# A change to a kernel

A Trainium2 kernel in raw Bass. Each change is traced through the code before it is run; then its result is given, and at the end why.

## The inputs

From the reference program:

~~~python
D_MODEL = 1024
BATCH = 1
SEQ = 256
DEPTH = 1
CHUNK = 64
D_RNN = 1280
H_RNN = 16
RNN_BLOCK = D_RNN // H_RNN
CONV_A = 4
LRU_C = 8.0
H_ATT = 16
HEAD_DIM = 64
D_ATT = H_ATT * HEAD_DIM
Q_BLOCK = 128
D_FF = 3 * D_MODEL
CONV_F = 3
N_BRANCH = 2
D_IN = 2 * D_RNN + 3 * D_ATT + H_ATT + N_BRANCH * D_MODEL
RMS_EPS = 1e-6
DEPTH_2 = 2
N_MIXERS = 2
N_A_LAYERS = (DEPTH_2 + 1) // 2
N_B_LAYERS = DEPTH_2 // 2
HGRN_EXPAND = 128
HGRN_HEADS = D_MODEL // HGRN_EXPAND
HGRN_FDIM = HGRN_HEADS * HGRN_EXPAND
HGRN_IDIM = D_MODEL // HGRN_HEADS
HGRN_CHUNK = 64
ATTN_HEADS = 8
ATTN_HEAD_DIM = D_MODEL // ATTN_HEADS
MOBA_BLOCK = 256
MOBA_TOPK = 3
MOBA_QCHUNK = 32
REL_BUCKETS = 32
REL_MAX_DISTANCE = 1024
D_FF_2 = -(-(8 * D_MODEL) // (3 * 256)) * 256
_drawn_inputs = setup_inputs
def setup_inputs(seed=0):
    out = dict(first_inputs(seed))
    for name, value in second_inputs(seed + 1).items():
        if name != "x":
            out[name + "_2"] = value
    return out
def setup_inputs(seed=0):
    import zlib
    import numpy as np
    out = dict(_drawn_inputs(seed))
    spreads = {}
    factors = {'b_rg_a': 8.0,
     'b_rg_x': 8.0,
     'b_merge': 8.0,
     'conv_f_b': 5.976,
     'norm_mix_2': 6.742,
     'norm_ffn_2': 4.567,
     'hgrn_lb_logits_2': 8.0,
     'hgrn_out_norm_2': 8.0,
     'final_norm_2': 2.832}
    for name, (base, spread) in spreads.items():
        noise = np.random.default_rng([zlib.crc32(name.encode()), seed]).standard_normal(out[name].shape)
        drawn = base * np.exp(spread * noise) if base else spread * noise
        out[name] = __import__('jax').numpy.asarray(drawn.astype(out[name].dtype))
    for name, factor in factors.items():
        out[name] = (out[name] * factor).astype(out[name].dtype)
    return out
~~~

## The kernel

This version passes the check below. Parts that the changes do not touch are left out, as marked.

~~~python
from contextlib import ExitStack
import concourse.bass as bass
from concourse import mybir
F32 = mybir.dt.float32
F32R = mybir.dt.float32r
I32 = mybir.dt.int32
ACT = mybir.ActivationFunctionType
ALU = mybir.AluOpType
AX = mybir.AxisListType
P = 128
S = 256
D = 1024
C = D // P
D_RNN = 1280
R = D_RNN // P
RNN_BLOCK = 80
H_FOX, DH_FOX = 16, 64
H_MOBA, DH_MOBA = 8, 128
BUCKETS = 32
F1 = 3 * D // P
F2 = 2816 // P
# ... lines 22 to 27 stand in the diff
HI_AHEAD, LO_AHEAD = 4, 3
PHASES = [("xa", R, R), ("v", C, C), ("gates", 8, 0), ("ga", R, R), ("qk", 2 * C, 2 * C), ("sa", C, C), ("sb", C, C),
          ("pa", R, C), ("pb", C, C), ("wo", C, C), ("up", 2 * F1, 2 * F1), ("down", F1, C),
          ("hf", C, C), ("hq", C, C), ("hi", C, C), ("hg", C, C), ("ho", C, C),
          ("up1", 2 * F2, 2 * F2), ("down1", 24, C), ("mv", C, C), ("mqk", 2 * C, 2 * C), ("mo", C, C),
          ("up2", 2 * F2, 2 * F2), ("down2", 24, C)]
PART, TILE = {}, {}
_p = _t = 0
for _name, _parts, _tiles in PHASES:
    PART[_name], TILE[_name] = _p, _t
# ... lines 38 to 49 left out
LEVELS = 8
UNITS = 82
def build(nc, stream, par_d, x_d, wf_d, table_d, onehot_d, ident_d, mask_d, lmask_d, out_d):
    scr = nc.dram_tensor("bias_rows", [H_MOBA, P, EXT], F32, kind="Internal")
    row = nc.dram_tensor("bias_row", [H_MOBA, EXT], F32, kind="Internal")
    with ExitStack() as ctx:
        def sb(name, shape, dt=F32):
            return ctx.enter_context(nc.sbuf_tensor(name, shape, dt))
        def sem(name):
            return ctx.enter_context(nc.semaphore(name))
        raw = sb("raw", [P, RING, BLK * P])
        w_hi = sb("w_hi", [P, RING, BLK * P], F32R)
        w_lo = sb("w_lo", [P, RING, BLK * P], F32R)
        h_hi = sb("h_hi", [P, C, S], F32R)
        h_lo = sb("h_lo", [P, C, S], F32R)
        u_hi = sb("u_hi", [P, F1, S], F32R)
# ... lines 66 to 72 stand in the diff
        wf = sb("wf", [P, C * H_FOX])
        att_s = sb("att_s", [P, 2, EXT])
        att_pt = sb("att_pt", [P, 2, EXT])
        stat_s = sb("att_stat", [P, 2, 8])
        ncum = sb("ncum", [H_FOX, S])
        cum_t = sb("cum_t", [P, 2, H_FOX])
        bank = [ctx.enter_context(nc.psum_tensor(f"bank{i}", [P, 512], F32)) for i in range(8)]
        def flat(ap):
            return ap.rearrange("p u t -> p (u t)")
        X = F[:, 52:60, :]
        RSTD = F[:, 81, :]
        SQT, ACC, SQL = F[:, 24, :], F[:, 25, :], F[:, 26, :]
        M = F[:, 12:20, :]
        SQ, HT = F[:, 60:68, :], F[:, 32:40, :]
# ... lines 87 to 92 left out
        WF_HI, WF_LO = (u[:, 2 * R + 2, 0:C * H_FOX] for u in (u_hi, u_lo))
        CUM_TWO, EYE_R = u_hi[:, 2 * R, :], u_hi[:, 2 * R + 1, 0:H_FOX]
        CUM_HI, CUM_LO = u_hi[0:H_FOX, 2 * R, :], u_hi[32:32 + H_FOX, 2 * R, :]
        SGA, SGB = F[:, 44:52, :], F[:, 52:60, :]
        RG, IG, ASQ = F[:, 60:70, :], F[:, 70:80, :], F[:, 48:50, :]
        PRA, PRB = F[:, 70:78, :], F[:, 0:8, :]
        UB, YB, GB, PB, GR = F[:, 0:4, :], F[:, 4:8, :], F[:, 8:10, :], F[:, 10:12, :], F[:, 0:2, :]
        FG, CUM, KK, QS = F[:, 0:8, :], F[:, 8:16, :], F[:, 16:24, :], F[:, 24:32, :]
        INP, OG = F[:, 32:40, :], F[:, 40:48, :]
        LM = flat(F[:, 48:52, :]).bitcast(I32).rearrange("p (l t) -> p l t", l=LEVELS)
        EB = [F[:, 0:8, :], F[:, 60:68, :]]
# ... lines 104 to 110 stand in the diff
            return par[:, COLS[name] + c:COLS[name] + c + 1]
        def dcol(name, e):
            return par[:, bass.ds(e + COLS[name], 1)]
# ... lines 114 to 119 stand in the diff
        x_in = [sem(f"x_half_in{i}") for i in range(2)]
        par_in, wf_in, tab_in, cst_in, x_back, lm_in, bias_in = (
            sem(n) for n in ("par_in", "wf_in", "table_in", "const_in", "x_back", "lmask_in", "bias_in"))
        row_out, ext_out, out_done = sem("bias_row_out"), sem("bias_rows_out"), sem("out_done")
        ones_ready = sem("ones_ready")
        sq_ready, stat_done, rms_ready, rstd_ready = (
            sem(n) for n in ("square_ready", "stat_done", "rms_ready", "rstd_ready"))
        ht_ready, hh_ready, hl_ready, x_ready = sem("h_ready"), sem("h_hi_ready"), sem("h_lo_ready"), sem("x_ready")
        post_t, post_pool = sem("post_scaled"), sem("post_scaled_by_pool")
        ext_mm, ext_ready = sem("bias_rows_made"), sem("bias_rows_ready")
        act_step, dve_step, pool_step = sem("act_step"), sem("dve_step"), sem("pool_step")
        der_ready, sp_ln, lb_exp = sem("derived_ready"), sem("softplus_ln"), sem("lb_exp")
        f_mm, f_ln, cum_ready, cumt_mm, cumt_ready, cum_split, cum_zero, cum_eye, qz_zero = (
            sem(n) for n in ("f_mm", "f_ln", "cum_ready", "cum_t_mm", "cum_t_ready", "cum_split", "cum_zeroed", "head_rows",
                             "queries_zeroed"))
        tap_done, taps_done, xch_ready, xcl_ready = (
            sem(n) for n in ("tap_done", "taps_done", "xc_hi_ready", "xc_lo_ready"))
        gates_evac, ix_done, tanh_done, decay_done, gain_done, root_done, scan_done, ya_done, yah, yal = (
            sem(n) for n in ("gates_evac", "ix_done", "tanh_done", "decay_done", "gain_done", "root_done",
                             "scan_done", "ya_done", "ya_hi_ready", "ya_lo_ready"))
        s_mm, s_evac, mx_done, negmax, exp_done, rsum_done, p_ready, pt_mm, pt_copied, pv_mm, y_hi, y_lo = (
            sem(n) for n in ("scores_mm", "scores_evac", "max_done", "negmax_ready", "exp_done", "rsum_ready",
                             "probs_ready", "probs_t_mm", "probs_t_copied", "pv_mm", "y_hi_ready", "y_lo_ready"))
        merged, mh, ml = sem("merged"), sem("merged_hi"), sem("merged_lo")
        pair_free, gate_ready, uh_ready, ul_ready = (
# ... lines 145 to 161 stand in the diff
        block = ctx.enter_context(nc.Block())
        def lin(i, m, c):
            return c if isinstance(i, int) else i * m + c
        class Chain:
# ... lines 166 to 176 left out
        LAST_BY_ACT = ["post", "post2", "final"]
# ... lines 178 to 185 left out
        def _(sp):
# ... lines 187 to 193 left out
            def load(i, c):
                sp.wait_ge(lo_ready, lin(i, RING, c) - RING + 1)
                src = (stream[bass.ds(lin(i, RING, c), 1), :, :].rearrange("o p f -> p (o f)")
# ... lines 197 to 204 left out
        def _(act):
            A = nc.scalar.activation
            def hi(i, m, c):
                if isinstance(i, int) and c >= PARTS:
                    return
                slot = c % RING
                act.wait_ge(landed[slot], lin(i, 16 * m // RING, 16 * (c // RING + 1)))
                A(w_hi[:, slot, :], raw[:, slot, :], ACT.Copy).then_inc(hi_ready, 1)
            def multiplied(c, i=0, m=0):
                act.wait_ge(part_done, lin(i, m, c + 1))
            def out_of(t):
                return bank[t % BANKS][:, 0:S]
            def rms(norm, columns=False):
                act.wait_ge(stat_done, NORMS[norm] + 1)
                A(RSTD, bank[4][:, 0:S], ACT.Sqrt, scale=1.0 / D, bias=der[:, D_EPS:D_EPS + 1]).then_inc(rms_ready, 1)
                if columns:
                    A(RCOL, bank[4][:, S:S + 2], ACT.Sqrt, scale=1.0 / D,
                      bias=der[:, D_EPS:D_EPS + 1]).then_inc(col_rms, 1)
# ... lines 223 to 242 left out
            for p in range(R // 2):
# ... lines 244 to 246 left out
                for t in pair:
                    act.wait_ge(evacuated, TILE["xa"] + t + 1)
                    A(XC[:, t, :], XA[:, t, :], ACT.Identity, scale=col("conv_w", 3 * R + t),
                      bias=col("conv_b", t)).then_inc(xc_tap, 1)
# ... lines 251 to 281 left out
            def token_pair(name, n, dst, scale):
                multiplied(PART[name] + n + 1)
                for tok in range(2):
                    src = out_of(TILE[name] + n + tok)
                    A(dst[:, 4 * tok + n // 2, :], src, ACT.Copy, scale=scale[:, tok:tok + 1]).then_inc(evacuated, 1)
                for j in range(2):
                    hi(0, 0, PART[name] + n + j + HI_AHEAD)
# ... lines 289 to 340 left out
            def merge_gate(n):
                act.wait_ge(evacuated, TILE["sa"] + n + 1)
                dst = (SGA if n < C else SGB)[:, n % C, :]
# ... lines 344 to 386 left out
            with act.Fori(0, 2 * F1 // 4) as i:
                A(touch, touch, ACT.Gelu_apprx_tanh)
                for p in range(2):
# ... lines 390 to 393 left out
                    for j in (2 * p, 2 * p + 1):
                        A(YB[:, j, :], UB[:, j, :], ACT.Identity, scale=dcol("fconv_w", i * 4 + (2 * 2 * F1 + j)),
                          bias=dcol("fconv_b", i * 4 + j)).then_inc(u_conv, 1)
# ... lines 397 to 400 left out
            for j in range(F1):
                multiplied(PART["down"] + j)
                if j == F1 - 1:
                    A(SQL, out_of(TILE["down"] + j // 3), ACT.Square).then_inc(last_sq, 1)
                if j % 3 == 2:
                    A(M[:, j // 3, :], out_of(TILE["down"] + j // 3), ACT.Copy).then_inc(evacuated, 1)
# ... lines 407 to 413 left out
            rms("n0")
            for t in range(C):
                act.wait_ge(evacuated, TILE["hf"] + t + 1)
                A(FG[:, t, :], FG[:, t, :], ACT.Sigmoid).then_inc(f_raw, 1)
                multiplied(PART["hf"] + t)
                hi(0, 0, PART["hf"] + t + HI_AHEAD)
            for t in range(C):
# ... lines 421 to 461 stand in the diff
                    if j < per * C - 1:
                        hi(0, 0, PART[name] + j + HI_AHEAD)
                    if j % per == per - 1:
                        split(norm, j // per)
                hi(0, 0, PART[name] + per * C - 1 + HI_AHEAD)
            def swiglu(name):
                with act.Fori(0, 2 * F2 // 4) as i:
                    A(touch, touch, ACT.Silu)
                    for j in range(4):
                        multiplied(PART[name] + j, i, 4)
                        if j % 2:
# ... lines 473 to 484 stand in the diff
                split("f0", j)
            hi(0, 0, PART["ho"] + C - 1 + HI_AHEAD)
            rms("f0")
            swiglu("up1")
            feed("down1", 3, "n1")
            rms("n1", columns=True)
            act.wait_ge(col_ready, 3)
# ... lines 492 to 531 left out
        def _(dve):
# ... lines 533 to 541 left out
            def multiplied(c, i=0, m=0):
                dve.wait_ge(part_done, lin(i, m, c + 1))
            def out_of(t):
                return bank[t % BANKS][:, 0:S]
            def step(name, j):
                lo(0, 0, PART[name] + j + LO_AHEAD)
            def columns(n):
                dve.wait_ge(col_mm, n)
                v.tensor_copy(RCOL, bank[4][:, S:S + 2]).then_inc(col_ready, 1)
# ... lines 551 to 557 left out
            def h_low(norm, c):
                dve.wait_ge(hh_ready, H_COUNT[norm] + c + 1)
                v.scalar_tensor_tensor(out=h_lo[:, c, :], in0=X[:, c, :], scalar=col(NEXT[norm], GAIN0[norm] + c),
                                       in1=h_hi[:, c, :].bitcast(F32), op0=ALU.mult,
                                       op1=ALU.subtract).then_inc(hl_ready, 1)
            def normed(dst, t):
                v.tensor_tensor(dst, out_of(t), RSTD, ALU.mult).then_inc(evacuated, 1)
            def add_normed(norm, gain, n0, after):
                rstd(norm)
                def scaled(c):
                    if c % 2 == 0:
                        dve.wait_ge(evacuated, TILE["wo" if norm == "post" else "down"] + c + 1)
                        v.tensor_tensor(M[:, c, :], M[:, c, :], RSTD, ALU.mult).then_inc(post_t, 1)
                scaled(0)
                for c in range(C):
# ... lines 573 to 576 left out
                    else:
                        dve.wait_ge(post_t, (n0 + c) // 2 + 1)
                    v.scalar_tensor_tensor(out=X[:, c, :], in0=M[:, c, :], scalar=col(gain, c), in1=X[:, c, :],
                                           op0=ALU.mult, op1=ALU.add).then_inc(x_ready, 1)
# ... lines 581 to 586 stand in the diff
            for c in range(C):
                h_low("mix", c)
                if c % 4 == 3:
                    lo(0, 0, c // 4)
            l0, l1 = (par[:, COLS["lb"] + C * r:COLS["lb"] + C * r + C] for r in range(2))
            chain.wait(v.tensor_tensor(der[:, D_LB:D_LB + C], l0, l1, ALU.max))
            for r, l in enumerate((l0, l1)):
                v.tensor_tensor(der[:, D_E + C * r:D_E + C * r + C], l, der[:, D_LB:D_LB + C],
                                ALU.subtract).then_inc(der_ready, 1)
# ... lines 596 to 598 left out
            v.tensor_tensor(WF_LO, wf[:, :], WF_HI.bitcast(F32), ALU.subtract).then_inc(wf_split, 1)
# ... lines 600 to 744 left out
            for t in range(C):
                last = (R * t + R - 1) // BLK
# ... lines 747 to 766 left out
            def up_pair(i, p, first=False):
# ... lines 768 to 774 left out
                for j in pair:
                    dve.wait_ge(u_conv, lin(i, 4, j + 1))
                    v.scalar_tensor_tensor(out=YB[:, j, 1:S], in0=UB[:, j, 0:S - 1],
                                           scalar=dcol("fconv_w", lin(i, 4, 2 * F1 + j)), in1=YB[:, j, 1:S],
                                           op0=ALU.mult, op1=ALU.add).then_inc(tap_done, 1)
                for j in pair:
                    dve.wait_ge(tap_done, lin(i, 4, j + 1))
                    v.scalar_tensor_tensor(out=YB[:, j, 2:S], in0=UB[:, j, 0:S - 2],
                                           scalar=dcol("fconv_w", lin(i, 4, j)), in1=YB[:, j, 2:S],
                                           op0=ALU.mult, op1=ALU.add).then_inc(taps_done, 1)
# ... lines 785 to 791 left out
            for j in range(F1):
                step("down", j)
            add_normed("post2", "ffn_post", C, "n0")
            def gate_key(t):
                dve.wait_ge(f_raw, t + 1)
                v.tensor_scalar(FG[:, t, :], FG[:, t, :], der[:, D_1LB + t:D_1LB + t + 1],
# ... lines 798 to 803 stand in the diff
                multiplied(PART["hf"] + t)
                normed(FG[:, t, :], TILE["hf"] + t)
                if t >= 1:
                    step("hf", t)
                    gate_key(t - 1)
            for t in range(C):
                multiplied(PART["hq"] + t)
                normed(QS[:, t, :], TILE["hq"] + t)
# ... lines 812 to 884 stand in the diff
                if t == C - 1:
# ... lines 886 to 891 stand in the diff
                v.tensor_tensor(X[:, t, :], X[:, t, :], M[:, t, :], ALU.add).then_inc(x_ready, 1)
                if t >= 1:
                    h_low("f0", t - 1)
            h_low("f0", C - 1)
            def add_branch(name, per, norm):
                for j in range(per * C):
                    step(name, j)
# ... lines 899 to 901 left out
                    if j % per == per - 1:
                        multiplied(PART[name] + j)
                        v.tensor_tensor(X[:, t, :], X[:, t, :], out_of(TILE[name] + t), ALU.add).then_inc(evacuated, 1)
# ... lines 905 to 966 left out
        def _(pool):
# ... lines 968 to 1024 left out
            def squares(norm, src, count, n0):
                N = C - 1 if norm in LAST_BY_ACT else C
                for c in range(N):
                    pool.wait_ge(count, n0 + c + 1)
                    if c == 0:
                        chain.wait(g.tensor_tensor(ACC, src[:, c, :], src[:, c, :], ALU.mult))
                    else:
                        chain.wait(g.tensor_tensor(SQT, src[:, c, :], src[:, c, :], ALU.mult))
                        ins = g.tensor_tensor(ACC, ACC, SQT, ALU.add)
                        if c < N - 1:
                            chain.wait(ins)
                        else:
                            ins.then_inc(acc_ready, 1)
# ... lines 1038 to 1041 left out
            def products(i, pair, pairs0, tiles_ready, t0):
# ... lines 1043 to 1049 left out
                g.tensor_tensor(dst_l, PB[:, pair:pair + 1, :], dst_h.bitcast(F32), ALU.subtract).then_inc(ul_ready, 1)
# ... lines 1051 to 1054 left out
            squares("post", M, evacuated, TILE["wo"])
            half_scaled("post")
            pair_sums("ffn")
            with pool.Fori(0, F1 // 2) as i:
                for pair in range(2):
                    products(i, pair, 0, taps_done, R)
# ... lines 1061 to 1085 stand in the diff
            for j, (a, e) in enumerate([(0, P), (P, EXT)]):
                pool.dma_start(BIAS[:, :, a:e], bass.AP(tensor=scr, offset=255 - P * j,
                               ap=[[EXT - 1, P], [P * EXT, H_MOBA], [1, e - a]])).then_inc(bias_in, 16)
            squares("n1", X, *X_SRC["n1"])
            squares("f1", X, *X_SRC["f1"])
# ... lines 1091 to 1097 left out
        def _(pe):
            mm = nc.tensor.matmul
# ... lines 1100 to 1104 left out
            def free_bank(i, m, t):
                if t >= BANKS or not isinstance(i, int):
                    pe.wait_ge(evacuated, lin(i, m, t - BANKS + 1))
            def tile(i, c, t, x_hi=h_hi, x_lo=h_lo, low=None, n0=0, blocks=range(BLK)):
                if blocks[0] == 0:
                    pe.wait_ge(lo_ready, lin(i, 4, c + 1))
                    free_bank(i, 4, t)
                for b in blocks:
                    if low is not None:
                        pe.wait_ge(low, n0 + b + 1)
                    last = three(bank[t % BANKS][:, 0:S], c % RING, b, x_hi[:, b, :], x_lo[:, b, :], b == 0,
                                 b == BLK - 1)
                if blocks[-1] == BLK - 1:
                    last.then_inc(part_done, 1)
# ... lines 1119 to 1122 left out
            def stat(norm, columns=False):
                pe.wait_ge(acc_ready, POOL_SUMS.index(norm) + 1)
                last = mm(bank[4][:, 0:S], ones[:, :], ACC, start=True, stop=norm not in LAST_BY_ACT)
                if norm in LAST_BY_ACT:
                    pe.wait_ge(last_sq, LAST_BY_ACT.index(norm) + 1)
                    last = mm(bank[4][:, 0:S], ones[:, :], SQL, start=False, stop=True)
                if columns:
                    for tok in range(2):
                        last = mm(bank[4][:, S + tok:S + tok + 1], ACC[:, tok * P:(tok + 1) * P], ones[:, 0:1],
# ... lines 1132 to 1136 left out
            def pair_stat(norm):
                for n, b in ((3, 3), (4, 5), (5, 7)):
                    pe.wait_ge(pair_sum, 5 * PAIR_SUMS.index(norm) + n)
                    last = mm(bank[4][:, 0:S], ones[:, :], SQ[:, b, :], start=(b == 3), stop=(b == C - 1))
                last.then_inc(stat_done, 1)
            def columns(norm):
                pe.wait_ge(rstd_ready, NORMS[norm] + 1)
                for tok in range(2):
                    last = mm(bank[4][:, S + tok:S + tok + 1], RSTD[0:1, tok * P:(tok + 1) * P], ones[0:1, 0:1],
                              start=True, stop=True)
                last.then_inc(col_mm, 1)
            def after_norm(norm, name, n):
# ... lines 1149 to 1151 left out
                for b in range(BLK):
                    pe.wait_ge(hl_ready, H_COUNT[norm] + b + 1)
                    for j in range(2):
                        last = three(bank[(t + j) % BANKS][:, 0:S], (c + j) % RING, b, h_hi[:, b, :], h_lo[:, b, :],
# ... lines 1156 to 1165 left out
            def token_tile(c, t, n, tok, low=None, n0=0):
                s0 = (c + n) % RING
                if tok == 0:
                    pe.wait_ge(lo_ready, c + n + 2)
                free_bank(0, 0, t + n + tok)
                out = bank[(t + n + tok) % BANKS][:, 0:S].rearrange("p (z f) -> p z f", z=2)
                ts = slice(tok * P, (tok + 1) * P)
                for b in range(BLK):
                    if low is not None:
                        pe.wait_ge(low, n0 + b + 1)
                    f = slice(b * P, (b + 1) * P)
                    mm(out, h_hi[:, b, ts], w_hi[:, s0:s0 + 2, f], start=(b == 0), stop=False)
                    mm(out, h_lo[:, b, ts], w_hi[:, s0:s0 + 2, f], start=False, stop=False)
                    last = mm(out, h_hi[:, b, ts], w_lo[:, s0:s0 + 2, f], start=False, stop=(b == BLK - 1))
                if tok == 1:
                    last.then_inc(part_done, 2)
            def down(name, KT, n0):
                for j in range(24):
# ... lines 1184 to 1187 left out
                    for b in range(min(BLK, KT - BLK * (j % 3))):
# ... lines 1189 to 1191 left out
                        last = three(bank[t % BANKS][:, 0:S], c % RING, b, u_hi[:, k, :], u_lo[:, k, :],
# ... lines 1193 to 1206 left out
            for c in range(C):
# ... lines 1208 to 1210 left out
                last = mm(out, WF_LO[:, ws], h_hi[:, c, :], start=False, stop=(c == C - 1))
# ... lines 1212 to 1217 left out
            for n in range(8):
# ... lines 1219 to 1223 left out
                for j, o in enumerate(GATE_PARTS[n % 2]):
                    out = bank[4 + 2 * (n % 2) + j // 2][:, j % 2 * S:j % 2 * S + S]
                    for k, f in enumerate(GATE_IN[o]):
                        last = three(out, c % RING, b, u_hi[:, 5 * g + f, :], u_lo[:, 5 * g + f, :], k == 0,
# ... lines 1228 to 1232 left out
            for b in range(2):
                last = nc.tensor.transpose(bank[7][:, b * H_FOX:(b + 1) * H_FOX], ncum[:, b * P:(b + 1) * P],
# ... lines 1235 to 1239 left out
            def transposes(n):
# ... lines 1241 to 1244 left out
                for j in range(3):
                    ks = slice(j * P, (j + 1) * P)
                    last = nc.tensor.transpose(bank[6][:, ks], att_s[:, b, ks], ident[:, :])
                last.then_inc(pt_mm, 1)
            def fox_scores(h):
# ... lines 1250 to 1254 left out
                for a, e, qb in ((0, P, 0), (P, EXT, 1)):
                    mm(out[:, a:e], QZ[h % 2][:, t, qb * P:(qb + 1) * P], K[:, t, 0:e - a], start=True, stop=False)
                    last = mm(out[:, a:e], sel, CUM_TWO[:, 0:e - a], start=False, stop=True)
# ... lines 1258 to 1283 left out
            tiles(PART["sb"], TILE["sb"], C)
            for t in range(C):
                for k in range(R):
# ... lines 1287 to 1293 left out
                    last = three(bank[(TILE["pa"] + t) % BANKS][:, 0:S], (PART["pa"] + n) % RING, b, u_hi[:, R + k, :],
                                 u_lo[:, R + k, :], k == 0, k == R - 1)
                    if b == BLK - 1:
                        last.then_inc(part_done, 1)
# ... lines 1298 to 1304 left out
            after_norm("ffn", "up", 2 * F1)
            down("down", F1, 0)
            stat("post2")
            keep_clock(20)
# ... lines 1309 to 1376 stand in the diff
            down("down1", F2, F1)
            for n in range(0, C, 2):
                for tok in range(2):
                    token_tile(PART["mv"], TILE["mv"], n, tok, hl_ready if n + tok == 0 else None, H_COUNT["n1"])
                    if n + tok == 0:
                        stat("n1", columns=True)
            def moba_scores(h):
                out = bank[4 + h % 2]
                pe.wait_ge(evacuated, TILE["mqk"] + 2 * h + 2)
                pe.wait_ge(s_evac, 2 * (H_FOX + h) - 2)
                mm(out[:, 0:P], MQ[:, h, 0:P], MK[:, h, 0:P], start=True, stop=True)
                mm(out[:, P:EXT], MQ[:, h, P:S], MK[:, h, :], start=True, stop=True).then_inc(s_mm, 1)
# ... lines 1389 to 1428 left out
def kernel(**inputs):
# ... lines 1430 to 1464 left out
    hq, hf, hi_, hg = (a["hgrn_w_in_2"][0][:, i * D:(i + 1) * D] for i in range(4))
# ... lines 1466 to 1468 left out
        parts_of(paired(np.concatenate([q, k], axis=1))), parts_of(sa), parts_of(sb_),
# ... lines 1470 to 1473 left out
        parts_of(mv), parts_of(paired(np.concatenate([mq, mk], axis=1))), parts_of(a["moba_w_out_2"][0]),
# ... lines 1475 to 1486 left out
    par = np.ascontiguousarray(par)
    assert par.shape == (P, NCOL)
    x_t = np.ascontiguousarray(a["x"][0].T.reshape(C, P, S).transpose(1, 0, 2))
    wf = np.ascontiguousarray(f.reshape(C, P, H_FOX).transpose(1, 0, 2).reshape(P, C * H_FOX))
    onehot = (np.arange(BUCKETS)[:, None] == bucket_of(255 - np.arange(EXT))[None, :]).astype(np.float32)
    ident = np.eye(P, dtype=np.float32)
# ... lines 1493 to 1500 stand in the diff
    nc = bacc.Bacc("TRN2", target_bir_lowering=False, num_devices=1)
    aps = [nc.dram_tensor("in_" + n, x.shape, mybir.dt.from_np(x.dtype), kind="ExternalInput").ap()
           for n, x in arrays.items()]
    out = nc.dram_tensor("out", (P, C, S), F32, kind="ExternalOutput").ap()
# ... lines 1505 to 1508 left out
~~~

## The check

Each version is built for the chip and then run in the instruction-level simulator with its race detector on. The run must end, and the outputs must be finite and agree with the reference within bounds. A version can fail by a data race, a semaphore race, a deadlock, NaN or inf, wrong values, a read of memory that it has not written, or a refusal by the build. The simulator fills memory that was never written with NaN and refuses most reads of bytes that still belong to an earlier tile.

## Change 1, to the kernel above

~~~diff
--- before.py
+++ after.py
@@ -22,6 +22,7 @@
 EPS = 1e-6
 LRU_C = 8.0
 NEG = -1.0e30
+TINY = 1.0e-18
 BLK = 8
 RING = 4
 BANKS = 4
@@ -66,7 +67,7 @@
         u_lo = sb("u_lo", [P, F1, S], F32R)
         F = sb("work", [P, UNITS, S])
         par = sb("par", [P, NCOL])
-        der = sb("derived", [P, 66])
+        der = sb("derived", [P, 67])
         ident = sb("ident", [P, P])
         mask = sb("mask", [P, EXT])
         ones = sb("ones", [P, P])
@@ -104,7 +105,8 @@
         PD = F[:, 68:76, :].rearrange("p u (z t) -> p (u z) t", z=2)
         PX = F[:, 76:80, :].rearrange("p u (z t) -> p (u z) t", z=2)
         ONES_ROW = F[:, 80, :]
-        OC, OH = F[:, 8:16, :], F[:, 16:24, :]
+        OH = F[:, 16:24, :]
+        CK, LK = KK, OG
         MQ, MK, MV = F[:, 0:8, :], F[:, 8:16, :], F[:, 32:40, :]
         BIAS = flat(F[:, 68:80, :]).rearrange("p (h e) -> p h e", h=H_MOBA)
         def col(name, c=0):
@@ -114,6 +116,7 @@
         D_SP, D_NSP, D_LB, D_1LB, D_T, D_E, D_EPS = 0, 10, 20, 28, 36, 46, 63
         touch = der[:, 62:63]
         RCOL = der[:, 64:66]
+        D_TINY = 66
         landed = [sem(f"part_landed{i}") for i in range(RING)]
         hi_ready, lo_ready = sem("hi_ready"), sem("lo_ready")
         part_done, evacuated = sem("part_done"), sem("evacuated")
@@ -145,17 +148,16 @@
             sem(n) for n in ("pair_free", "gate_ready", "u_hi_ready", "u_lo_ready"))
         f_ready, k_ready, logf_ready, hcum_ready = sem("f_ready"), sem("k_ready"), sem("logf_ready"), sem("hcum_ready")
         pd_zero, one_row = sem("pd_zeroed"), sem("ones_row_ready")
-        arg_ready, dec_ready, x_low, x_up, lev_mm, lev_sel, px_copied = (
-            sem(n) for n in ("level_arg", "level_decay", "level_keys", "level_queries", "level_mm", "level_taken",
-                             "cross_copied"))
-        o_mm, o_evac, o_gated = sem("o_mm"), sem("o_evac"), sem("o_gated")
+        arg_ready, dec_ready, x_up, lev_mm, lev_sel, px_copied = (
+            sem(n) for n in ("level_args", "level_decay", "level_queries", "level_mm", "level_taken", "cross_copied"))
+        logk_ready, ck_ready, pair_keys = sem("log_keys"), sem("keys_in_logs"), sem("neighbour_keys")
+        o_mm, o_sq, o_sum, o_gated = sem("o_mm"), sem("o_squared"), sem("o_squares_added"), sem("o_gated")
         bias_masked = sem("bias_masked")
         acc_ready, col_rms, col_ready = sem("squares_summed"), sem("column_rms"), sem("column_rstd")
         u_conv, f_raw, q_ready, og_ready = sem("conv_tap_ready"), sem("forget_sigmoid"), sem("q_ready"), sem("og_ready")
         oh_hi, oh_lo = sem("o_hi_ready"), sem("o_lo_ready")
         tap_step, col_mm, ga_normed = sem("tap_step"), sem("column_mm"), sem("ga_normed")
-        arg_up, last_sq, pair_sum, xc_tap = (
-            sem(n) for n in ("level_arg_later", "last_square", "squares_paired", "xc_tap_ready"))
+        last_sq, pair_sum, xc_tap = sem("last_square"), sem("squares_paired"), sem("xc_tap_ready")
         wf_split, f_normed, sg_ready, ht_pool, fin_scaled = (
             sem(n) for n in ("wf_split", "f_normed", "merge_gate_ready", "result_by_pool", "result_scaled"))
         square_done, b_done, gelu_done = (sem(n) for n in ("decay_squared", "b_done", "gelu_done"))
@@ -421,41 +423,52 @@
                 if t == 2:
                     act.wait_ge(k_ready, C)
                     A(CUM, FG, ACT.Ln).then_inc(logf_ready, 1)
+                    A(LK, KK, ACT.Ln, bias=der[:, D_TINY:D_TINY + 1]).then_inc(logk_ready, 1)
+                if t == 5:
+                    kodd, eodd = (flat(x).rearrange("p (n b) -> p n b", b=2)[:, :, 1:2] for x in (KK, EB[1]))
+                    A(eodd, kodd, ACT.Copy).then_inc(pair_keys, 1)
                 act.wait_ge(evacuated, TILE["hq"] + t + 1)
                 A(QS[:, t, :], QS[:, t, :], ACT.Silu).then_inc(q_ready, 1)
                 multiplied(PART["hq"] + t)
                 hi(0, 0, PART["hq"] + t + HI_AHEAD)
             A(touch, touch, ACT.Exp)
+            def level_decay(l):
+                act.wait_ge(arg_ready, 2 * (l - 1))
+                A(EB[l % 2], EB[l % 2], ACT.Exp).then_inc(dec_ready, 1)
+            def gate_tile(t):
+                multiplied(PART["hg"] + t)
+                hi(0, 0, PART["hg"] + t + HI_AHEAD)
             act.wait_ge(col_ready, 2)
-            for l in range(1, LEVELS + 1):
-                e, n = EB[l % 2], 2 * (l - 1)
-                act.wait_ge(arg_ready, l)
-                act.wait_ge(arg_up, l)
-                A(e, e, ACT.Exp).then_inc(dec_ready, 1)
-                if l == LEVELS:
-                    act.wait_ge(evacuated, TILE["hg"] + C - 2)
-                    A(OG[:, 0:C - 2, :], OG[:, 0:C - 2, :], ACT.Sigmoid).then_inc(og_ready, 1)
-                if n < C:
-                    token_pair("hi", n, INP, RCOL)
-                else:
-                    for j in range(2):
-                        if l == LEVELS and j == 1:
-                            for g in range(2):
-                                act.wait_ge(lev_mm, 4 + 2 * (LEVELS - 1) + g + 1)
-                                A(PX[:, 4 * g:4 * g + 4, :], bank[4 + g][:, :].rearrange("p (h t) -> p h t", h=4),
-                                  ACT.Copy).then_inc(px_copied, 1)
-                        multiplied(PART["hg"] + n - C + j)
-                        hi(0, 0, PART["hg"] + n - C + j + HI_AHEAD)
+            level_decay(2)
+            for n in range(0, C, 2):
+                token_pair("hi", n, INP, RCOL)
+                level_decay(3 + n // 2)
+            for t in range(0, 4, 2):
+                gate_tile(t)
+                gate_tile(t + 1)
+                level_decay(7 + t // 2)
+            gate_tile(4)
+            gate_tile(5)
+            act.wait_ge(evacuated, TILE["hg"] + C - 2)
+            A(OG[:, 0:C - 2, :], OG[:, 0:C - 2, :], ACT.Sigmoid).then_inc(og_ready, 1)
+            gate_tile(6)
+            for g in range(2):
+                act.wait_ge(lev_mm, 2 * LEVELS + g + 1)
+                A(PX[:, 4 * g:4 * g + 4, :], bank[4 + g][:, :].rearrange("p (h t) -> p h t", h=4),
+                  ACT.Copy).then_inc(px_copied, 1)
+            gate_tile(7)
             act.wait_ge(evacuated, TILE["hg"] + C)
             A(OG[:, C - 2:C, :], OG[:, C - 2:C, :], ACT.Sigmoid).then_inc(og_ready, 1)
+            A(touch, touch, ACT.Sqrt)
+            def head_hi(c):
+                act.wait_ge(o_gated, c + 1)
+                A(u_hi[:, c, :], OH[:, c, :], ACT.Copy).then_inc(oh_hi, 1)
             for c in range(C):
                 act.wait_ge(o_mm, c + 1)
-                A(OC[:, c, :], bank[5 + c % 3][:, 0:S], ACT.Copy).then_inc(o_evac, 1)
+                A(SQ[:, c, :], bank[5 + c % 3][:, 0:S], ACT.Square).then_inc(o_sq, 1)
                 if c >= 1:
-                    act.wait_ge(o_gated, c)
-                    A(u_hi[:, c - 1, :], OH[:, c - 1, :], ACT.Copy).then_inc(oh_hi, 1)
-            act.wait_ge(o_gated, C)
-            A(u_hi[:, C - 1, :], OH[:, C - 1, :], ACT.Copy).then_inc(oh_hi, 1)
+                    head_hi(c - 1)
+            head_hi(C - 1)
             def feed(name, per, norm):
                 for j in range(per * C):
                     multiplied(PART[name] + j)
@@ -473,12 +486,14 @@
                             act.wait_ge(evacuated, lin(i, 4, TILE[name] + j))
                             A(GB[:, j // 2, :], GR[:, j // 2, :], ACT.Silu).then_inc(gate_ready, 1)
                         hi(i, 4, PART[name] + j + HI_AHEAD)
-            for j in range(2):
+            multiplied(PART["ho"])
+            hi(0, 0, PART["ho"] + HI_AHEAD)
+            rms("o")
+            for j in (1, 2):
                 multiplied(PART["ho"] + j)
                 hi(0, 0, PART["ho"] + j + HI_AHEAD)
-            rms("o")
             for j in range(C):
-                if j >= 2:
+                if j >= 3:
                     multiplied(PART["ho"] + j)
                     if j < C - 1:
                         hi(0, 0, PART["ho"] + j + HI_AHEAD)
@@ -581,6 +596,7 @@
                     if c >= 1:
                         h_low(after, c - 1)
                 h_low(after, C - 1)
+            v.memset(der[:, D_TINY:D_TINY + 1], TINY)
             v.memset(der[:, D_EPS - 1:D_EPS + 1], EPS).then_inc(der_ready, 1)
             v.memset(ones[:, :], 1.0).then_inc(ones_ready, 1)
             dve.wait_ge(par_in, 16)
@@ -798,6 +814,9 @@
                                 der[:, D_LB + t:D_LB + t + 1], ALU.mult, ALU.add).then_inc(f_ready, 1)
                 dve.wait_ge(f_ready, t + 1)
                 v.tensor_scalar(KK[:, t, :], FG[:, t, :], -1.0, 1.0, ALU.mult, ALU.add).then_inc(k_ready, 1)
+            def halves(ap, l):
+                w = flat(ap).rearrange("p (n b) -> p n b", b=2 ** l)
+                return w[:, :, 0:2 ** (l - 1)], w[:, :, 2 ** (l - 1):]
             step("hf", 0)
             rstd("n0")
             for t in range(C):
@@ -812,73 +831,94 @@
                 step("hq", t)
                 if t == 0:
                     gate_key(C - 1)
+                if t == 1:
+                    dve.wait_ge(f_ready, C)
+                    dve.wait_ge(k_ready, C)
+                    v.tensor_tensor(halves(EB[1], 1)[0], halves(KK, 1)[0], halves(FG, 1)[1],
+                                    ALU.mult).then_inc(pair_keys, 1)
                 if t == 2:
                     dve.wait_ge(one_row, 1)
                     dve.wait_ge(logf_ready, 1)
                 for c in {2: [0, 1], 3: [2], 4: [3], 5: [4, 5], 6: [6], 7: [7]}.get(t, []):
                     v.tensor_tensor_scan(CUM[:, c, :], ONES_ROW, CUM[:, c, :], 0.0, ALU.mult,
                                          ALU.add).then_inc(hcum_ready, 1)
-            def halves(ap, l):
-                w = flat(ap).rearrange("p (n b) -> p n b", b=2 ** l)
-                return w[:, :, 0:2 ** (l - 1)], w[:, :, 2 ** (l - 1):]
-            def level_args(l):
-                low, _ = halves(CUM, l)
-                elow, _ = halves(EB[l % 2], l)
+            def level_args(l, later=True, earlier=True):
+                low, up = halves(CUM, l)
+                elow, eup = halves(EB[l % 2], l)
                 n, h = low.shape[1], low.shape[2]
                 mid = low[:, :, h - 1:h].to_broadcast([P, n, h])
                 if l >= 3:
-                    dve.wait_ge(lev_mm, 4 + 2 * (l - 2))
-                v.tensor_tensor(elow, mid, low, ALU.subtract).then_inc(arg_ready, 1)
-            def level_keys(l):
-                klow, _ = halves(KK, l)
-                elow, _ = halves(EB[l % 2], l)
-                dve.wait_ge(dec_ready, l)
-                v.tensor_tensor(elow, elow, klow, ALU.mult).then_inc(x_low, 1)
+                    dve.wait_ge(lev_mm, 2 * (l - 1))
+                if later:
+                    v.tensor_tensor(eup, up, mid, ALU.subtract).then_inc(arg_ready, 1)
+                if earlier:
+                    v.tensor_tensor(elow, mid, halves(CK, l)[0], ALU.subtract).then_inc(arg_ready, 1)
+            def level_queries(l):
+                eup = halves(EB[l % 2], l)[1]
+                dve.wait_ge(dec_ready, l - 1)
+                v.tensor_tensor(eup, eup, halves(QS, l)[1], ALU.mult).then_inc(x_up, 1)
             def take(l):
-                if l == 0:
-                    for g in range(4):
-                        dve.wait_ge(lev_mm, g + 1)
-                        v.copy_predicated(PD[:, 4 * g:4 * g + 4, :], LM[:, 0:1, :].to_broadcast([P, 4, P]),
-                                          bank[4 + g][:, :].rearrange("p (n t) -> p n t", n=4)).then_inc(lev_sel, 1)
-                    return
-                b = 2 ** l
+                b = 2 ** max(l, 1)
+                h = b // 2
+                part = slice(0, h) if l == 0 else slice(h, b)
                 for g in range(2):
-                    dve.wait_ge(lev_sel, 4 if l == 1 else 4 + 2 * (l - 2) + g + 1)
-                    dve.wait_ge(lev_mm, 4 + 2 * (l - 1) + g + 1)
-                    dst = PD[:, 8 * g:8 * g + 8, :].rearrange("p z (n b) -> p z n b", b=b)[:, :, :, b // 2:]
-                    pick = LM[:, l:l + 1, :].rearrange("p l (n b) -> p l n b", b=b)[:, :, :, b // 2:]
-                    src = bank[4 + 2 * (l % 2) + g][:, :].rearrange("p (z n b) -> p z n b", z=8, b=b // 2)
-                    v.copy_predicated(dst, pick.to_broadcast([P, 8, P // b, b // 2]), src).then_inc(lev_sel, 1)
+                    if l >= 1:
+                        dve.wait_ge(lev_sel, 2 * (l - 1) + g + 1)
+                    dve.wait_ge(lev_mm, 2 * l + g + 1)
+                    dst = PD[:, 8 * g:8 * g + 8, :].rearrange("p z (n b) -> p z n b", b=b)[:, :, :, part]
+                    pick = LM[:, l:l + 1, :].rearrange("p l (n b) -> p l n b", b=b)[:, :, :, part]
+                    src = bank[4 + 2 * (l % 2) + g][:, :].rearrange("p (z n b) -> p z n b", z=8, b=h)
+                    v.copy_predicated(dst, pick.to_broadcast([P, 8, P // b, h]), src).then_inc(lev_sel, 1)
+            def gate_evict(t):
+                multiplied(PART["hg"] + t)
+                normed(OG[:, t, :], TILE["hg"] + t)
+            columns(2)
             dve.wait_ge(hcum_ready, C)
+            dve.wait_ge(pair_keys, 2)
+            level_args(2, earlier=False)
+            step("hi", 0)
             dve.wait_ge(lm_in, 16)
             dve.wait_ge(pd_zero, 1)
-            level_args(1)
-            columns(2)
-            for l in range(1, LEVELS + 1):
-                n = 2 * (l - 1)
+            take(0)
+            dve.wait_ge(logk_ready, 1)
+            v.tensor_tensor(CK, CUM, LK, ALU.subtract).then_inc(ck_ready, 1)
+            dve.wait_ge(ck_ready, 1)
+            level_args(2, later=False)
+            level_queries(2)
+            step("hi", 1)
+            for l in range(3, LEVELS + 1):
+                level_args(l)
+                take(l - 2)
+                n = 2 * (l - 2)
                 step("hi", n)
-                if l < LEVELS:
-                    level_args(l + 1)
-                level_keys(l)
-                take(l - 1)
+                level_queries(l)
+                if l >= 7:
+                    dve.wait_ge(evacuated, TILE["hg"])
+                    gate_evict(2 * (l - 7))
+                    gate_evict(2 * (l - 7) + 1)
                 step("hi", n + 1)
-                if n == C:
-                    dve.wait_ge(evacuated, TILE["hg"])
-                for t in (n - C, n - C + 1):
-                    if t >= 0:
-                        multiplied(PART["hg"] + t)
-                        normed(OG[:, t, :], TILE["hg"] + t)
-            for c in range(C + 1):
-                if c < C:
-                    dve.wait_ge(og_ready, 1 if c < C - 2 else 2)
-                    dve.wait_ge(o_evac, c + 1)
-                    v.scalar_tensor_tensor(out=OH[:, c, :], in0=OC[:, c, :], scalar=col("out_norm", c), in1=OG[:, c, :],
-                                           op0=ALU.mult, op1=ALU.mult).then_inc(o_gated, 1)
-                if c >= 1:
-                    dve.wait_ge(oh_hi, c)
-                    v.tensor_tensor(u_lo[:, c - 1, :], OH[:, c - 1, :], u_hi[:, c - 1, :].bitcast(F32),
-                                    ALU.subtract).then_inc(oh_lo, 1)
-            for t in range(3):
+            gate_evict(4)
+            gate_evict(5)
+            take(LEVELS - 1)
+            step("hg", 6)
+            gate_evict(6)
+            step("hg", 7)
+            gate_evict(7)
+            def gated(c):
+                dve.wait_ge(og_ready, 1 if c < C - 2 else 2)
+                dve.wait_ge(o_mm, c + 1)
+                v.scalar_tensor_tensor(out=OH[:, c, :], in0=bank[5 + c % 3][:, 0:S], scalar=col("out_norm", c),
+                                       in1=OG[:, c, :], op0=ALU.mult, op1=ALU.mult).then_inc(o_gated, 1)
+            def head_lo(c):
+                dve.wait_ge(oh_hi, c + 1)
+                v.tensor_tensor(u_lo[:, c, :], OH[:, c, :], u_hi[:, c, :].bitcast(F32),
+                                ALU.subtract).then_inc(oh_lo, 1)
+            gated(0)
+            for c in range(1, C):
+                gated(c)
+                head_lo(c - 1)
+            head_lo(C - 1)
+            for t in range(2):
                 step("ho", t)
             rstd("o")
             for t in range(C):
@@ -886,6 +926,8 @@
                     step("ho", t)
                 multiplied(PART["ho"] + t)
                 normed(M[:, t, :], TILE["ho"] + t)
+                if t == 0:
+                    step("ho", 2)
                 if 3 <= t < C - 1:
                     step("ho", t)
                 dve.wait_ge(evacuated, TILE["ho"] + t + 1)
@@ -1061,25 +1103,12 @@
             squares("post2", M, evacuated, TILE["down"])
             half_scaled("post2")
             pair_sums("n0")
-            def halves(ap, l):
-                w = flat(ap).rearrange("p (n b) -> p n b", b=2 ** l)
-                return w[:, :, 0:2 ** (l - 1)], w[:, :, 2 ** (l - 1):]
-            def level_args(l):
-                low, up = halves(CUM, l)
-                n, h = low.shape[1], low.shape[2]
-                if l >= 3:
-                    pool.wait_ge(lev_mm, 4 + 2 * (l - 2))
-                g.tensor_tensor(halves(EB[l % 2], l)[1], up, low[:, :, h - 1:h].to_broadcast([P, n, h]),
-                                ALU.subtract).then_inc(arg_up, 1)
-            pool.wait_ge(hcum_ready, C)
-            level_args(1)
-            for l in range(1, LEVELS + 1):
-                if l < LEVELS:
-                    level_args(l + 1)
-                w, q = halves(EB[l % 2], l)[1], halves(QS, l)[1]
-                pool.wait_ge(dec_ready, l)
-                g.tensor_tensor(w, w, q, ALU.mult).then_inc(x_up, 1)
-            squares("o", OC, o_evac, 0)
+            pool.wait_ge(o_sq, 2)
+            g.tensor_tensor(ACC, SQ[:, 0, :], SQ[:, 1, :], ALU.add).then_inc(o_sum, 1)
+            for c in range(2, C):
+                pool.wait_ge(o_sq, c + 1)
+                pool.wait_ge(o_sum, c - 1)
+                g.tensor_tensor(ACC, ACC, SQ[:, c, :], ALU.add).then_inc(acc_ready if c == C - 1 else o_sum, 1)
             squares("f0", X, *X_SRC["f0"])
             swiglu("up1", F1)
             pool.wait_ge(ext_out, 16)
@@ -1309,68 +1338,76 @@
             after_norm("n0", "hf", 2 * C)
             columns("n0")
             def level_mm(l):
+                b = 2 ** max(l, 1)
+                h = b // 2
+                keys, queries = (KK if l == 0 else EB[l % 2]), (QS if l < 2 else EB[l % 2])
+                part = slice(0, h) if l == 0 else slice(h, b)
+                if l >= 2:
+                    pe.wait_ge(x_up, l - 1)
                 for g in range(2):
-                    if l <= 2:
-                        pe.wait_ge(lev_sel, 3 + g if l == 1 else 4)
-                    else:
-                        pe.wait_ge(lev_sel, 4 + 2 * (l - 3) + g + 1)
+                    if l >= 2:
+                        pe.wait_ge(lev_sel, 2 * (l - 2) + g + 1)
                     for j in range(8):
                         c, tok = (8 * g + j) // 2, slice(j % 2 * P, (j % 2 + 1) * P)
                         out = bank[4 + 2 * (l % 2) + g][:, j * P // 2:(j + 1) * P // 2]
-                        later = EB[l % 2][:, c, tok].rearrange("p (n b) -> p n b", b=2 ** l)[:, :, 2 ** (l - 1):]
-                        last = mm(out.rearrange("p (n b) -> p n b", b=2 ** (l - 1)), EB[l % 2][:, c, tok], later,
-                                  start=True, stop=True)
-                    last.then_inc(lev_mm, 1)
-            def diagonal_mm():
-                for g in range(4):
-                    for j in range(4):
-                        c, tok = (4 * g + j) // 2, slice(j % 2 * P, (j % 2 + 1) * P)
-                        last = mm(bank[4 + g][:, j * P:(j + 1) * P], KK[:, c, tok], QS[:, c, tok], start=True,
+                        later = queries[:, c, tok].rearrange("p (n b) -> p n b", b=b)[:, :, part]
+                        last = mm(out.rearrange("p (n b) -> p n b", b=h), keys[:, c, tok], later, start=True,
                                   stop=True)
                     last.then_inc(lev_mm, 1)
             def across_mm():
+                pe.wait_ge(x_up, LEVELS - 1)
                 for g in range(2):
-                    pe.wait_ge(lev_sel, 4 + 2 * (LEVELS - 3) + g + 1)
+                    pe.wait_ge(lev_sel, 2 * (LEVELS - 2) + g + 1)
                     for j in range(4):
                         c = 4 * g + j
                         last = mm(bank[4 + g][:, j * P:(j + 1) * P], EB[0][:, c, 0:P], EB[0][:, c, P:S], start=True,
                                   stop=True)
                     last.then_inc(lev_mm, 1)
-            for l in range(1, LEVELS + 1):
+            def hi_tile(n, tok):
+                token_tile(PART["hi"], TILE["hi"], n, tok)
+            def hg_tile(t):
+                tile(0, PART["hg"] + t, TILE["hg"] + t)
+            hi_tile(0, 0)
+            pe.wait_ge(k_ready, C)
+            pe.wait_ge(q_ready, C)
+            pe.wait_ge(col_ready, 2)
+            level_mm(0)
+            hi_tile(0, 1)
+            pe.wait_ge(pair_keys, 2)
+            level_mm(1)
+            for l in range(2, LEVELS):
                 n = 2 * (l - 1)
-                if n < C:
-                    token_tile(PART["hi"], TILE["hi"], n, 0)
-                    if l == 1:
-                        pe.wait_ge(k_ready, C)
-                        pe.wait_ge(q_ready, C)
-                        pe.wait_ge(col_ready, 2)
-                        diagonal_mm()
-                    token_tile(PART["hi"], TILE["hi"], n, 1)
-                else:
-                    for t in (n - C, n - C + 1)[:2 if l < LEVELS else 1]:
-                        tile(0, PART["hg"] + t, TILE["hg"] + t)
-                pe.wait_ge(x_low, l)
-                pe.wait_ge(x_up, l)
-                if l < LEVELS:
-                    level_mm(l)
-                else:
-                    across_mm()
-            tile(0, PART["hg"] + C - 1, TILE["hg"] + C - 1)
-            pe.wait_ge(lev_sel, 4 + 2 * (LEVELS - 1))
-            pe.wait_ge(px_copied, 2)
-            for c in range(C):
+                for j in range(2):
+                    if n < C:
+                        hi_tile(n, j)
+                    else:
+                        hg_tile(n - C + j)
+                level_mm(l)
+            hg_tile(6)
+            across_mm()
+            hg_tile(7)
+            def head(c):
                 out = bank[5 + c % 3]
                 if c >= 3:
-                    pe.wait_ge(o_evac, c - 2)
+                    pe.wait_ge(o_sq, c - 2)
+                    pe.wait_ge(o_gated, c - 2)
                 def it(tok):
                     return flat(INP[:, 4 * tok:4 * tok + 4, :])[:, c * P:(c + 1) * P]
                 mm(out[:, 0:P], it(0), PD[:, 2 * c, :], start=True, stop=True)
                 mm(out[:, P:S], it(0), PX[:, c, :], start=True, stop=False)
                 mm(out[:, P:S], it(1), PD[:, 2 * c + 1, :], start=False, stop=True).then_inc(o_mm, 1)
-            tile(0, PART["ho"], TILE["ho"], u_hi, u_lo, low=oh_lo)
-            for t in (1, 2):
-                tile(0, PART["ho"] + t, TILE["ho"] + t, u_hi, u_lo)
+            def out_blocks(b):
+                for t in range(3):
+                    tile(0, PART["ho"] + t, TILE["ho"] + t, u_hi, u_lo, oh_lo, 0, range(b, b + 1))
+            pe.wait_ge(lev_sel, 2 * LEVELS)
+            pe.wait_ge(px_copied, 2)
+            for c in range(C):
+                head(c)
+                if c >= 2:
+                    out_blocks(c - 2)
+            out_blocks(C - 2)
             stat("o")
+            out_blocks(C - 1)
             for t in range(3, C):
                 tile(0, PART["ho"] + t, TILE["ho"] + t, u_hi, u_lo)
             after_norm("f0", "up1", 2 * F2)
@@ -1493,8 +1530,9 @@
     causal = np.where(np.arange(P)[None, :] <= np.arange(P)[:, None], 0.0, NEG).astype(np.float32)
     mask = np.concatenate([causal, np.zeros((P, P), np.float32), causal], axis=1)
     s, t = np.arange(P)[:, None], np.arange(P)[None, :]
-    lmask = np.stack([s == t] + [(s >> l == t >> l) & (s >> (l - 1) != t >> (l - 1)) & (s < t)
-                                 for l in range(1, LEVELS)], axis=1).astype(np.int32)
+    lmask = np.stack([s == t, (s >> 1 == t >> 1) & (s <= t)]
+                     + [(s >> l == t >> l) & (s >> (l - 1) != t >> (l - 1)) & (s < t)
+                        for l in range(2, LEVELS)], axis=1).astype(np.int32)
     arrays = {"stream": stream, "par": par, "x_t": x_t, "wf": wf,
               "table": np.ascontiguousarray(a["rel_bias_table_2"]), "onehot": onehot, "ident": ident,
               "mask": mask, "lmask": np.ascontiguousarray(lmask)}
~~~

### Trace

1. Hunks in order.
- Adds `TINY`; `der` widens to 67 columns, `D_TINY = 66`.
- `OC` goes; `CK` aliases `KK` (units 16:24), `LK` aliases `OG` (40:48).
- Semaphores: `x_low`, `arg_up`, `o_evac` go; `logk_ready`, `ck_ready`, `pair_keys`, `o_sq`, `o_sum` come.
- ACT: `Ln` of `KK` into `LK`; odd key columns copied into `EB[1]`; level loop unrolled; head outputs squared from `bank[5 + c % 3]` into `SQ`; `rms("o")` one part earlier.
- DVE: memset of `TINY`; even columns of `EB[1]`; both halves of the level arguments; `CK = CUM - LK`; new `take` counts; `gated` reads `bank[5 + c % 3]`; `step("ho", 2)` moved.
- Pool: level work removed; sums `SQ` into `ACC`.
- PE: `level_mm(0..7)`, `across_mm`, `head` interleaved with `out_blocks`, `stat("o")` before the last block.
- Host: level-1 mask includes the diagonal.

2. `TINY`. `v.memset(der[:, D_TINY:D_TINY + 1], TINY)` carries no increment; the next memset increments `der_ready`. Column 66 exists in 67. ACT reads it as bias after `act.wait_ge(k_ready, C)`, and `k_ready` comes from DVE instructions far later in that engine's FIFO queue, several behind same-engine waits. The bias keeps `Ln` finite where `KK` is 0.

3. `EB[1]` is units 60:68, the same bytes as `SQ`. DVE writes even columns at t == 1 after `f_ready` and `k_ready` reach C; ACT writes odd columns at t == 5, after its `k_ready` wait at t == 2. The elements are disjoint. Earlier PE reads of `SQ` in `pair_stat` end with `stat_done`, met through `rms("n0")` and `rstd("n0")` before these writes. `pair_keys` takes one increment from each engine, and both waiters ask for 2, the full count, so no ambiguous wait.

`FG` shares units 0:8 with `EB[0]`. `level_args(2, earlier=False)` writes there after `dve.wait_ge(pair_keys, 2)`, which covers the DVE read of `FG`; `logf_ready` covered ACT's read at t == 2.

4. `CK` overwrites `KK`. Who still reads `KK`? ACT's `Ln` (`logk_ready` 1 waited), ACT's odd copy and DVE's product (`pair_keys` 2 waited), PE's `level_mm(0)` (`take(0)` waits `lev_mm` 1, then 2). `level_mm(1)` reads `EB[1]` and `QS`. All readers are behind waits. `level_args(2, later=False)` follows `dve.wait_ge(ck_ready, 1)`.

`LK` in `OG` is read once, before `ck_ready`; `gate_evict` writes `OG` only later on DVE.

5. Level counters. `lev_mm`: level l gives 2l+1, 2l+2; across gives 17, 18. ACT waits `2 * LEVELS + g + 1` = 17, 18. `lev_sel`: take(l) gives 2l+1, 2l+2, ending at 16 for take(7); PE waits 16. `arg_ready`: level 2 gives 1, 2; `level_decay(2)` waits 2; level 8 gives 14, `level_decay(8)` waits 14. `dec_ready` l−1 and `x_up` l−1 agree for l = 2..8; across waits 7.

`level_args(3)` waits `lev_mm` 4, the end of `level_mm(1)`, the last reader of `EB[1]`; l = 8 waits 14, the end of level 6. `level_mm(2)` reuses banks 4, 5 after `lev_sel` 1, 2; across waits 13, 14, from take(6). Bank 4 at level 0 is behind `col_ready` 2. Counts agree.

6. Can the level chain lock? PE order at l = 2: `hi_tile(2, 0)` needs `lo_ready` for hi parts up to 3, issued as `step("hi", 0)` (0 + 3) before take(0). At l = 3, parts 4, 5 come from `step("hi", 1)` and n = 2. The `lo` of part 5 needs slot 1 free, done at `hi_tile(0, 1)`, and `hi` of part 5, issued in the first `token_pair`, before `level_decay(3)`. At l = 6, `hg_tile(2)` and `(3)` wait `evacuated` for hi tiles, made by ACT in the n = 6 pair. At l = 7, `hg_tile(4)` needs `gate_evict(0)`, which follows `level_queries(7)`; that needs `level_decay(7)`, after `gate_tile(0)`, `(1)` and `arg_ready` 12, hence `lev_mm` 12 from level 5, already issued. `hg_tile(6)` needs evict 2, after `level_queries(8)`, needing `lev_mm` 14, issued earlier. The chain advances. The bodies of `lo` and `load` are left out.

`evacuated` changes source from ACT to DVE behind `dve.wait_ge(evacuated, TILE["hg"])`, so its increments stay ordered.

7. Values. Level 0 writes even columns where s == t. Level 1, odd column t: row s = t uses `k_t` (odd copy), row s = t−1 uses `k_{t-1} f_t`; the mask selects both. Levels ≥ 2: `exp(mid - CUM + ln k)` = `k exp(mid - CUM)`, exponent at most about 0. Shapes: each j fills 64 columns, 8 × 64 = 512. The arithmetic matches.

8. The head banks. Who reads `bank[5 + c % 3]` after `o_mm`?
ACT: `act.wait_ge(o_mm, c + 1)`, then `A(SQ[:, c, :], bank[5 + c % 3][:, 0:S], ACT.Square).then_inc(o_sq, 1)`.
DVE: `dve.wait_ge(og_ready, ...)`, `dve.wait_ge(o_mm, c + 1)`, then `scalar_tensor_tensor(... in0=bank[5 + c % 3][:, 0:S] ...)`.
The removed code had DVE wait `o_evac` and read SBUF `OC`; that wait went with it.

c = 0, bank 5: ACT's Square waits `o_mm` ≥ 1. `gated(0)` waits `og_ready` ≥ 1, given by the first Sigmoid long before the Square, and `o_mm` ≥ 1. DVE never waits on `o_sq`; ACT's first `o_gated` wait is `head_hi(0)`, after Square(1). Neither read is ordered against the other.
c = 3, bank 5: Square(3) follows `head_hi(1)`, `o_gated` ≥ 2 only. `gated(3)` follows `head_lo(1)`, `oh_hi` ≥ 2, which is after Square(2) only. Both are released by `o_mm` 4.
c = 7, bank 6: Square(7) follows `o_gated` ≥ 6; `gated(7)` follows `oh_hi` ≥ 6 and `og_ready` 2; again no edge.

The Trainium skill, "PSUM — Partial Sum Buffer", states that two different engines on one bank × quadrant at once raise `PSUM_COLLISION`, a ScalarE read with a VectorE read included, and that colliding readers get wrong data. Both reads span all 128 partitions of the same columns. This is a PSUM bank conflict on every head.

9. Writes into those banks. Head 0..2 follow `lev_sel` 16 and `px_copied` 2, covering banks 5, 6, 7. Head c ≥ 3 waits `o_sq` and `o_gated` c−2, both readers of head c−3. Closed on the write side.

10. Remaining places. Squares overwrite `EB[1]`; `o_mm` follows `level_mm(7)` in matmul completion order. `OH` overwrites `CK`, last read by `level_args(8)`, covered through `dec_ready` 7. Pool: c = 2 waits `o_sq` 3, `o_sum` 1; c = 7 waits 8 and 6 and increments `acc_ready` once. `out_blocks(0)` needs `lo_ready` for ho parts 0..2; `step("hg", 7)` gives part 2 before `gated(0)`. The three open groups sit in three separate banks. `out_blocks(7)` makes `part_done` for ho 0, then ACT issues `hi` of ho 4 and `rms("o")`; DVE's `step("ho", 1)` needs that `hi`, then `rstd("o")`: no cycle.

11. Weighing. Counters, aliases and arithmetic close. The one open fault is the pair of unordered ScalarE and VectorE reads of banks 5–7 from step 8, with no semaphore edge on any schedule, first at c = 0 on bank 5. The forecast is a PSUM bank conflict reported as a data race; the remaining doubt is whether the detector counts read against read.

Verdict before the run: it fails with a data race (chance of passing: 22 in 100).

### Result

The version failed with a data race.

~~~text
PsumBankConflict: PSUM bank conflict (core 0): Activation READ(bank5) and the earlier DVE READ(bank5) both use PSUM bank 5, partitions 0-31, and nothing orders them: the earlier instruction is DVE instruction #792 and engine Activation is only synchronized with DVE instructions through #791.
Prior Instruction I-3026 : DVE TensorScalarPtr wait:S[o_mm]>=1 out=[dt.float32@work_set+4096:[[20992, 128], [1, 256]]] in=[dt.float32@bank5_set:[[512, 128], [1, 256]], dt.float32@par_set+368:[[385, 128], [1, 1]], dt.float32@work_set+10240:[[20992, 128], [1, 256]]] op0=AluOpType.mult reverse0=False op1=AluOpType.mult reverse1=False apply_transpose=False is_tensor_scalar_addr=False is_scalar_tensor_tensor=True is_tensor_tensor_scan=False negate_second_output=False  update:S[o_gated]++1
Current Instruction I-1176 : ACT Activation wait:S[o_mm]>=1 out=[dt.float32@work_set+15360:[[20992, 128], [1, 256]]] in=[dt.float32@bank5_set:[[512, 128], [1, 256]], 0, 1, 0] func=ActivationFunctionType.Square  update:S[o_squared]++1
~~~

## Trying a fix

Step 8 found it: I-3026 (DVE #792) is `gated(0)`, I-1176 the `Square` for c = 0, both released by `o_mm` ≥ 1 on bank 5. `gated(c)` must wait for that Square's `o_sq`, as the removed `o_evac` wait did; this covers banks 5 to 7.

~~~diff
--- before.py
+++ after.py
@@ -907,5 +907,5 @@
             def gated(c):
                 dve.wait_ge(og_ready, 1 if c < C - 2 else 2)
-                dve.wait_ge(o_mm, c + 1)
+                dve.wait_ge(o_sq, c + 1)
                 v.scalar_tensor_tensor(out=OH[:, c, :], in0=bank[5 + c % 3][:, 0:S], scalar=col("out_norm", c),
                                        in1=OG[:, c, :], op0=ALU.mult, op1=ALU.mult).then_inc(o_gated, 1)
~~~

Square(c) waits for `o_mm` c + 1, so `o_sq` c + 1 orders both the head's matmuls and ScalarE's read before `gated(c)`. Square(c) itself needs only `o_gated` c − 1, through `head_hi(c - 2)`, so no cycle forms; `head(c)` still waits for both readers of its bank. Counts and space stay as they are. The remaining risk is a later fault that the stop at c = 0 hid, or a value out of bounds; both look unlikely. Chance of passing: 87 in 100.

The patched version passed the check.

The pass confirms the edge from `o_sq` to `gated(c)` in the simulator; the patched version was not run on a chip. The patch cures the fault and gives up only the freedom of VectorE's read of a head's bank to run before or beside ScalarE's. The cause's "must wait for that Square's `o_sq`" is too strong: an edge in either direction would order the two reads.

## Why change 1 failed

The rule comes from the Trainium skill, "PSUM — Partial Sum Buffer": two engines may not access one bank and quadrant at once, read against read included. Before the change ACT alone read these head outputs in PSUM, and DVE read the SBUF copy `OC` behind `o_evac`. The page reports error status 1004 and mostly wrong data for colliding readers, so the fault would be met on a chip whenever the two reads overlap.

The trace in hindsight. Step 8 decided it, and the run bears it out at c = 0. Step 6's remark that the body of `load` is left out is too broad, since its opening wait on `lo_ready` is printed. Step 6's "slot 1" fits only a count from the first hi part: if parts are numbered by adding up `PHASES`, hi begins at part 182, and its parts 1 and 5 share ring slot 3. The argument from `hi_tile(0, 1)` is not affected. The result settles step 11's doubt: the detector counts read against read on a PSUM bank. The conflicts on later heads were not reached by the failing run; they follow from the code. Step 6 rested on the left-out body of `lo` and the left-out rest of `load`; step 10's closing chain did too, and on `rstd`, without saying so. Step 7 asserted agreement without the reference's formulas. The patched version keeps the level code unchanged, and its pass supports steps 2 to 7 in the simulator only. The trace named no second fault, and the run of the patched version showed none.

To carry over. When a change lets two engines access one PSUM bank and quadrant, for instance by removing a PSUM-to-SBUF copy so that ScalarE and VectorE each read the matmul's bank directly, check that waits on completion semaphores order the two accesses. Either may go first, and a chain of waits through other instructions serves as well as a direct one. A shared wait on the matmul's semaphore does not order the two reads against each other, and two reads of one bank and quadrant at once collide.
